# A change to a kernel

A Trainium2 kernel in Tile. Each change is traced through the code before it is run; then its result is given, and at the end why.

## The inputs

From the reference program:

~~~python
D_MODEL = 1024
BATCH = 1
SEQ = 256
DEPTH = 1
MOBA_HEAD_DIM = 64
MOBA_HEADS = (D_MODEL // 2) // MOBA_HEAD_DIM
MOBA_WIDTH = MOBA_HEADS * MOBA_HEAD_DIM
MOBA_BLOCK = 256
MOBA_TOPK = 3
Q_BLOCK = 128
GLA_HEADS = 4
GLA_VAL_DIM = (D_MODEL // 2) // GLA_HEADS
GLA_KEY_DIM = GLA_VAL_DIM // 2
GLA_VWIDTH = GLA_HEADS * GLA_VAL_DIM
GLA_KWIDTH = GLA_HEADS * GLA_KEY_DIM
GLA_GATE_RANK = 16
GLA_GATE_TAU = 16.0
GLA_CHUNK = 64
MIX_WIDTH = MOBA_WIDTH + GLA_VWIDTH
IN_COLS = 3 * MOBA_WIDTH + 2 * GLA_KWIDTH + 2 * GLA_VWIDTH + GLA_GATE_RANK
D_FF = 256 * ((8 * D_MODEL // 3 + 255) // 256)
CONV_WIDTH = 3
ROPE_THETA = 10000.0
EPS = 1e-6
kernel_name = "hymba_moba_gla_convglu"
_drawn_inputs = setup_inputs
def setup_inputs(seed: int = 0) -> dict:
    key = jax.random.key(seed)
    ks = jax.random.split(key, 16)
    f32 = jnp.float32
    D, L = D_MODEL, DEPTH
    nrm = lambda k, shape, fan: jax.random.normal(k, shape, f32) * (fan ** -0.5)
    return {
        "x": jax.random.normal(ks[0], (BATCH, SEQ, D), f32),
        "attn_norm_g": 1.0 + 0.02 * jax.random.normal(ks[1], (L, D), f32),
        "w_in": nrm(ks[2], (L, D, IN_COLS), D),
        "w_gate_up": nrm(ks[3], (L, GLA_GATE_RANK, GLA_KWIDTH), GLA_GATE_RANK),
        "b_gate": 0.1 * jax.random.normal(ks[4], (L, GLA_KWIDTH), f32),
        "gla_norm_g": 1.0 + 0.02 * jax.random.normal(ks[5], (L, GLA_HEADS, GLA_VAL_DIM), f32),
        "w_out": nrm(ks[6], (L, MIX_WIDTH, D), MIX_WIDTH),
        "ffn_norm_g": 1.0 + 0.02 * jax.random.normal(ks[7], (L, D), f32),
        "w_ffn_up": nrm(ks[8], (L, D, 2 * D_FF), D),
        "conv_w": nrm(ks[9], (L, CONV_WIDTH, 2 * D_FF), CONV_WIDTH),
        "conv_b": 0.02 * jax.random.normal(ks[10], (L, 2 * D_FF), f32),
        "w_ffn_down": nrm(ks[11], (L, D_FF, D), D_FF),
        "final_norm_g": 1.0 + 0.02 * jax.random.normal(ks[12], (D,), f32),
    }
def setup_inputs(seed=0):
    import zlib
    import numpy as np
    out = dict(_drawn_inputs(seed))
    spreads = {}
    factors = {'attn_norm_g': 2.83,
     'b_gate': 3.184,
     'gla_norm_g': 6.462,
     'ffn_norm_g': 4.105,
     'conv_b': 4.192,
     'final_norm_g': 2.892}
    for name, (base, spread) in spreads.items():
        noise = np.random.default_rng([zlib.crc32(name.encode()), seed]).standard_normal(out[name].shape)
        drawn = base * np.exp(spread * noise) if base else spread * noise
        out[name] = __import__('jax').numpy.asarray(drawn.astype(out[name].dtype))
    for name, factor in factors.items():
        out[name] = (out[name] * factor).astype(out[name].dtype)
    return out
~~~

## The kernel

This version passes the check below.

~~~python
from contextlib import ExitStack
import numpy as np
import concourse.bass as bass
import concourse.tile as tile
from concourse import mybir
from concourse._compat import with_exitstack
F32 = mybir.dt.float32
F32R = mybir.dt.float32r
I32 = mybir.dt.int32
AF = mybir.ActivationFunctionType
ALU = mybir.AluOpType
D = 1024
S = 256
KT = 8
HM, HD = 8, 64
HG, DK, DV = 4, 64, 128
RANK = 16
WARM = 7
TAU = 16.0
DFF = 2816
NP = DFF // 128
EPS = 1e-6
NG = 256 + RANK + 256
LEVELS = [1, 2, 4, 8, 16, 32]
P_FG, P_BG, P_CW, P_CB = 0, 8, 10, 10 + 3 * 2 * NP
NPAR = P_CB + 2 * NP
@with_exitstack
def trunk_kernel(ctx: ExitStack, tc: tile.TileContext, xT_d, wG_d, w5_d, wo_d, up_d, dn_d,
                 par_d, gla_g_d, fin_g_d, wgu_d, cos_d, sin_d, causal_d, lvl_d, ident_d, out_d):
    nc = tc.nc
    V, A, T, DMA = nc.vector, nc.scalar, nc.tensor, nc.sync
    ctx.enter_context(tc.manual_schedule(engines={mybir.EngineType.PE}))
    const = ctx.enter_context(tc.tile_pool(name="const", bufs=1))
    ring = ctx.enter_context(tc.tile_pool(name="ring", bufs=1))
    main = ctx.enter_context(tc.tile_pool(name="main", bufs=1))
    ps_acc = ctx.enter_context(tc.tile_pool(name="ps_acc", bufs=4, space=bass.MemoryType.PSUM))
    ps_att = ctx.enter_context(tc.tile_pool(name="ps_att", bufs=4, space=bass.MemoryType.PSUM))
    def acc():
        return ps_acc.tile([128, 512], F32, name="acc")
    def att():
        return ps_att.tile([128, 512], F32, name="att")
    A.preload_act_table_set("natural_log_exp_and_others")
    par = const.tile([128, NPAR], F32, name="par")
    cos = const.tile([128, S], F32, name="cos")
    sin = const.tile([128, S], F32, name="sin")
    lvl = const.tile([128, len(LEVELS), 32], F32, name="lvl")
    ident = const.tile([128, 128], F32, name="ident")
    id64 = const.tile([128, 64], F32, name="id64")
    wgu = const.tile([RANK, 256], F32, name="wgu")
    ones = const.tile([128, 128], F32R, name="ones")
    eps = const.tile([128, 1], F32, name="eps")
    one = const.tile([128, 1], F32, name="one")
    nc.gpsimd.memset(one, 1.0)
    nc.gpsimd.memset(eps, EPS)
    warm = const.tile([128, 128], F32, name="warm", tag="warm")
    V.memset(warm, 0.0)
    V.tensor_scalar(ones, warm, 1.0, None, op0=ALU.add)
    wp = att()
    def warming(n, w):
        for _ in range(n):
            T.matmul(wp[:, :w], warm, warm[:, :w], start=True, stop=True)
    warming(WARM, 128)
    RAW, SPL = 4, 3
    class Slot:
        def __init__(self, src, n, pieces=1):
            self.src, self.n, self.piece = src, n, n // pieces
        def load(self):
            self.raw = ring.tile([128, 2048], F32, name="raw", bufs=RAW)
            for a in range(0, self.n, self.piece):
                DMA.dma_start(self.raw[:, a:a + self.piece], self.src[:, a:a + self.piece])
        def alloc(self):
            self.hi = ring.tile([128, 2048], F32R, name="hi", bufs=SPL)
            self.lo = ring.tile([128, 2048], F32R, name="lo", bufs=SPL)
        def split_hi(self, a, b):
            A.activation(self.hi[:, a:b], self.raw[:, a:b], AF.Copy)
        def split_lo(self, a, b):
            V.tensor_sub(self.lo[:, a:b], self.raw[:, a:b], self.hi[:, a:b])
            if b == self.n:
                load_next()
        def split(self, a, b):
            self.split_hi(a, b)
            self.split_lo(a, b)
        def view(self, w):
            k = self.n // w
            return (self.hi[:, :self.n].rearrange("p (k w) -> p k w", k=k),
                    self.lo[:, :self.n].rearrange("p (k w) -> p k w", k=k))
    def mm3(out, sh, sl, mh, ml, first, last, **kw):
        T.matmul(out, sh, mh, start=first, stop=False, **kw)
        T.matmul(out, sh, ml, start=False, stop=False, **kw)
        T.matmul(out, sl, mh, start=False, stop=last, **kw)
    steps = [(g, k) for g in range(3) for k in range(2)] + [(g, k) for g in range(3) for k in range(2, 8)]
    steps += [(g, k) for g in range(3, 6) for k in range(8)]
    slots = []
    for n in range(4):
        slots.append(Slot(wG_d[:, 2 * n:2 * n + 2, :].rearrange("p k w -> p (k w)"), 2 * NG))
        if n == 0:
            slots += [Slot(w5_d[g, 0][:, :1024], 1024, 2 - g) for g in range(2)]
    for g in range(2):
        slots += [Slot(w5_d[g, 0][:, 1024:], 1024), Slot(w5_d[g, 1], 2048, 2 - g)]
    for g in range(2, 5):
        for h in range(2):
            slots.append(Slot(w5_d[g, h], 2048))
    where = {}
    for k in range(KT):
        where[0, k] = (0, 3, 4, 5)[k // 2], k % 2
        for g in (1, 2):
            where[g, k] = ((g, k), (4 + 2 * g, k - 2), (5 + 2 * g, k - 4))[min(k // 2, 2)]
        for g in range(3, 6):
            where[g, k] = 10 + 2 * (g - 3) + k // 4, k % 4
    for kh in range(2):
        for jg in range(2):
            slots.append(Slot(wo_d[kh, jg], 2048))
    ups = []
    for i in range(NP):
        ups.append(Slot(up_d[i], 2048))
    items = slots + ups
    nload = [0]
    def load_next():
        if nload[0] < len(items):
            items[nload[0]].load()
            nload[0] += 1
    xg = main.tile([128, KT + KT * S], F32, name="xg")
    pag = xg[:, :KT]
    xT = xg[:, KT:].rearrange("p (k t) -> p k t", k=KT)
    ah = main.tile([128, KT, S], F32R, name="ah", tag="ah")
    al = main.tile([128, KT, S], F32R, name="al", tag="al")
    xsqs = main.tile([128, KT, S], F32, name="xsqs", tag="mh")
    ml = main.tile([128, KT, S], F32R, name="ml")
    rsx = main.tile([128, 8], F32, name="rsx")
    slots[0].raw = ring.tile([128, 2048], F32, name="raw", bufs=RAW)
    def load_x(k0, k1):
        a, b = (KT + S * k0 if k0 else 0), KT + S * k1
        DMA.dma_start(xg[:, a:b], xT_d[:, a:b])
    load_x(0, 1)
    for a, b in ((0, 272), (272, NG), (NG, 2 * NG)):
        DMA.dma_start(slots[0].raw[:, a:b], slots[0].src[:, a:b])
        if b == NG:
            load_x(1, 2)
    nload[0] = 1
    load_next()
    load_next()
    load_x(2, 4)
    load_next()
    load_x(4, 8)
    def xsplit(k):
        A.activation(ah[:, k], xT[:, k], AF.Copy, scale=pag[:, k:k + 1])
        V.scalar_tensor_tensor(al[:, k], xT[:, k], pag[:, k:k + 1], ah[:, k],
                               op0=ALU.mult, op1=ALU.subtract)
    def rsqrt_t(r, ss, n, tmp, between=lambda: None):
        v, t = tmp
        V.tensor_scalar(v, ss, 1.0 / n, EPS, op0=ALU.mult, op1=ALU.add)
        A.activation(t, ss, AF.Ln, scale=1.0 / n, bias=eps)
        A.activation(r, t, AF.Exp, scale=-0.5)
        between()
        V.tensor_mul(t, r, r)
        V.scalar_tensor_tensor(t, t, -0.5, v, op0=ALU.mult, op1=ALU.mult)
        V.scalar_tensor_tensor(r, t, 1.5, r, op0=ALU.add, op1=ALU.mult)
    ap_ = ctx.enter_context(ExitStack())
    at = ap_.enter_context(tc.tile_pool(name="attn", bufs=1))
    gqk = at.tile([128, 2, NG], F32, name="gqk")
    gqT = at.tile([128, 2, S], F32, name="gqT")
    gkT = at.tile([128, 2, S], F32, name="gkT")
    gk1 = at.tile([128, 2, S], F32, name="gk1")
    q1 = at.tile([128, 256], F32, name="q1")
    dec = [at.tile([128, 512 >> i], F32, name=f"dec{i}") for i in range(7)]
    q128 = at.tile([128, 2, 64], F32, name="q128")
    k128 = at.tile([128, 2, 64], F32, name="k128")
    ATd = at.tile([128, 8, 64], F32, name="ATd")
    AT = at.tile([128, 8, 128], F32, name="ATf")
    AT01 = at.tile([128, 4, 128], F32, name="AT01")
    wgs = at.tile([128, 256], F32R, name="wgs")
    lrs = at.tile([128, 2, 8, RANK], F32R, name="lrs")
    lrT = at.tile([128, S], F32R, name="lrT")
    nc.gpsimd.memset(AT[64:128, :, 0:64], 0.0)
    nc.gpsimd.memset(wgs.bitcast(F32), 0.0)
    nc.gpsimd.memset(lrs.bitcast(F32), 0.0)
    mqT = at.tile([128, 4, S], F32, name="mqT")
    mkT = at.tile([128, 4, S], F32, name="mkT")
    mv = at.tile([128, 2, 512], F32, name="mv")
    gv = at.tile([128, 2, 512], F32, name="gv")
    gr = at.tile([128, 2, 512], F32, name="gr")
    glag = at.tile([128, 512], F32, name="glag")
    sm = at.tile([128, 64], F32, name="sm")
    causal = at.tile([128, 384], F32, name="causal")
    def rstd(tt):
        return rsx[:, tt:tt + 1]
    st = {}
    HALVES = (slice(0, 64), slice(64, 128))
    def xsq(n):
        A.activation(xsqs[:, 2 * n:2 * n + 2], xT[:, 2 * n:2 * n + 2], AF.Square)
    def xadd(n):
        V.tensor_add(xsqs[:, 0:2], xsqs[:, 0:2], xsqs[:, 2 * n:2 * n + 2])
    def xsum():
        s1 = at.tile([128, S], F32, name="s1")
        V.tensor_add(s1, xsqs[:, 0], xsqs[:, 1])
        st["s1"] = s1
        st["mh"] = main.tile([128, KT, S], F32R, name="mh", tag="mh")
    def xnorm(between):
        p = st["G"][0][1][:, 256:258]
        for tt in range(2):
            T.matmul(p[:, tt:tt + 1], st["s1"][:, tt * 128:(tt + 1) * 128], one,
                     start=True, stop=True)
        rsqrt_t(rsx[:, 0:2], p, D, (rsx[:, 4:6], rsx[:, 6:8]), between)
    def xrow():
        p = att()
        for tt in range(2):
            T.matmul(p[:, tt * 128:(tt + 1) * 128], rstd(tt).to_broadcast([128, 128]), ident,
                     is_transpose=True, start=True, stop=True)
        for t in (cos, sin):
            V.tensor_mul(t, t, p[:, :S])
    def g_evac(tt):
        a, b = st["G"][tt]
        A.activation(gqk[:, tt, 0:272], a[:, :272], AF.Copy, scale=rstd(tt))
        A.activation(gqk[:, tt, 272:528], b[:, :256], AF.Copy, scale=rstd(tt))
    def g_wgs():
        for i in range(2):
            A.activation(wgs[32 * i:32 * i + RANK], wgu, AF.Copy)
        for i in range(2, 4):
            V.tensor_sub(wgs[32 * i:32 * i + RANK], wgu, wgs[0:RANK])
    def g_lr_split():
        lr = gqk[:, :, None, 256:272].to_broadcast([128, 2, 2, RANK])
        l4 = lrs.rearrange("p a (n two z) r -> p a n two z r", two=2, z=2)[:, :, :, :, 0]
        V.tensor_copy(l4[:, :, :, 0], lr)
        V.tensor_sub(l4[:, :, :, 1], lr, l4[:, :, :, 0])
    def g_transpose_lr():
        p = att()
        for tt in range(2):
            T.transpose(p[:, tt * 128:(tt + 1) * 128].bitcast(F32R), lrs[:, tt].rearrange("p n r -> p (n r)"), identr)
        A.activation(lrT, p[:, :S], AF.Copy)
    def g_transpose(which):
        p = att()
        o, dst, sc = ((0, gqT, DK ** -0.5), (272, gkT, 1.0))[which]
        for pr in range(2):
            for tt in range(2):
                c = pr * S + tt * 128
                T.transpose(p[:, c:c + 128], gqk[:, tt, o + pr * 128:o + (pr + 1) * 128], ident)
        A.activation(dst.rearrange("p a t -> p (a t)"), p, AF.Copy, scale=sc)
        if which:
            A.activation(gk1.rearrange("p a t -> p (a t)"), p, AF.Copy)
    def g_diag():
        dgp = at.tile([128, 2, 256], F32, name="e", bufs=2)
        V.scalar_tensor_tensor(dgp, gqk[:, :, 0:256], DK ** -0.5, gqk[:, :, 272:528],
                               op0=ALU.mult, op1=ALU.mult)
        V.tensor_add(id64, ident[:, 0:64], ident[:, 64:128])
        dg = at.tile([128, 2, 2, 2], F32, name="dg")
        for tt in range(2):
            V.tensor_reduce(dg[:, :, tt, :], dgp[:, tt].rearrange("p (a h d) -> p a h d", a=2, h=2),
                            axis=mybir.AxisListType.X, op=ALU.add)
        st["dg"] = dg.rearrange("p a b c -> p (a b c)")
    def g_diag2(i0):
        for i in range(i0, i0 + 4):
            A.activation(ATd[:, i], id64, AF.Copy, scale=st["dg"][:, i:i + 1])
    def g_gate_mm():
        st["z"] = [att()[:, :S] for _ in range(2)]
        for pr in range(2):
            T.matmul(st["z"][pr], wgs[:, pr * 128:(pr + 1) * 128], lrT, start=True, stop=True)
    def g_gate():
        z = st["z"]
        e = at.tile([128, 512], F32, name="e", bufs=2)
        mn = at.tile([128, 512], F32, name="d")
        for pr in range(2):
            b = par[:, P_BG + pr:P_BG + pr + 1]
            A.activation(e[:, pr * S:(pr + 1) * S], z[pr], AF.Abs, bias=b)
            V.tensor_scalar(mn[:, pr * S:(pr + 1) * S], z[pr], b, 0.0, op0=ALU.add, op1=ALU.min)
        A.activation(e, e, AF.Exp, scale=-1.0)
        A.activation(e, e, AF.Ln, bias=1.0)
        st["mn"], st["ln"] = mn, e
    def g_decay():
        V.tensor_sub(st["mn"], st["mn"], st["ln"])
        A.activation(dec[0], st["mn"], AF.Exp, scale=1.0 / TAU)
    gqf = gqT.rearrange("p a t -> p (a t)")
    gkf = gkT.rearrange("p a t -> p (a t)")
    def two(x, b):
        return x.rearrange("p (n two b) -> p n two b", two=2, b=b)
    def lvl_u(l):
        b = LEVELS[l]
        if l == 0:
            V.tensor_mul(q1, two(gqf, 1)[:, :, 1, 0], two(dec[0], 1)[:, :, 1, 0])
            V.tensor_mul(two(gqf, 1)[:, :, 0, 0], two(gqf, 1)[:, :, 0, 0], two(dec[0], 1)[:, :, 0, 0])
            return
        c = b // 2
        dc = two(dec[l - 1], 1)
        n = 512 // b
        q = q1.rearrange("p (n c) -> p n c", c=1) if l == 1 else two(gqf, c)[:, :, 1]
        V.tensor_mul(two(gqf, c)[:, :, 1], q, dc[:, :, 0].to_broadcast([128, n, c]))
        V.tensor_mul(two(gkf, c)[:, :, 0], two(gkf, c)[:, :, 0], dc[:, :, 1].to_broadcast([128, n, c]))
        V.tensor_mul(dec[l], dc[:, :, 0, 0], dc[:, :, 1, 0])
    def lvl_u64():
        c = 32
        dc = two(dec[5], 1)
        V.tensor_mul(two(gqf, c)[:, :, 1], two(gqf, c)[:, :, 1], dc[:, :, 0].to_broadcast([128, 8, c]))
        V.tensor_mul(two(gkf, c)[:, :, 0], two(gkf, c)[:, :, 0], dc[:, :, 1].to_broadcast([128, 8, c]))
        V.tensor_mul(dec[6], dc[:, :, 0, 0], dc[:, :, 1, 0])
        d6 = dec[6].rearrange("p (a b c) -> p a b c", a=2, b=2)
        V.tensor_mul(q128, gqT[:, :, 192:256], d6[:, :, 1, 0:1].to_broadcast([128, 2, 64]))
        V.tensor_mul(k128, gkT[:, :, 0:64], d6[:, :, 0, 1:2].to_broadcast([128, 2, 64]))
    def keep(l):
        return (q1, gk1.rearrange("p a t -> p (a t)")) if l == 0 else (st["s1"], dec[0])
    def lvl_keep():
        q, k = keep(1)
        A.activation(q.rearrange("p (n b) -> p n b", b=2), two(gqf, 2)[:, :, 1], AF.Copy)
        A.activation(k, gkf, AF.Copy)
    def lvl_c(l, p, c):
        b = LEVELS[l]
        for g in range(4):
            for j in range(2):
                for h in range(2):
                    ps = slice(64 * h, 64 * h + 64)
                    a = g * 128 + 64 * j
                    if l < 2:
                        q, k = keep(l)
                        q = q[ps, a // 2:a // 2 + 32]
                    else:
                        q, k = two(gqf[ps, a:a + 64], b)[:, :, 1], gkf
                    T.matmul(p[h][64 * j:64 * j + 64, c + 32 * g:c + 32 * g + 32], k[ps, a:a + 64], q,
                             start=True, stop=True)
        st["lv", l] = (p, c)
    def lvl_d_(l):
        b = LEVELS[l]
        p, c = st["lv", l]
        n = 32 // b
        for h in range(2):
            o = ATd.rearrange("p (g h) (n two b) -> p g h n two b", h=2, two=2, b=b)[:, :, h, :, 1, :]
            m = lvl[:, l].bitcast(I32).rearrange("p (n b) -> p n b", b=b)[:, None].to_broadcast([128, 4, n, b])
            V.copy_predicated(o, m, p[h][:, c:c + 128].rearrange("p (g n b) -> p g n b", g=4, b=b))
    def lvl_first():
        p = [att() for _ in range(2)]
        for l in range(2):
            lvl_c(l, p, 128 * l)
    def lvl_join():
        A.activation(AT[64:128, :, 64:128], ATd[64:128], AF.Copy)
        A.activation(AT[0:64, :, 0:64], ATd[0:64], AF.Copy)
    def lvl_last():
        p = [att() for _ in range(2)]
        for g in range(4):
            for h in range(2):
                ps = slice(64 * h, 64 * h + 64)
                c = 64 * (g % 2)
                T.matmul(p[h][HALVES[g // 2], c:c + 64], gkf[ps, g * 128:g * 128 + 64],
                         gqf[ps, g * 128 + 64:(g + 1) * 128], start=True, stop=True)
        for pr in range(2):
            for t, q in enumerate((gqT[:, pr, 128:192], q128[:, pr])):
                for j, k in enumerate((k128[:, pr], gkT[:, pr, 64:128])):
                    for h in range(2):
                        ps = slice(64 * h, 64 * h + 64)
                        c = 128 + pr * 128 + 64 * t
                        T.matmul(p[h][64 * j:64 * j + 64, c:c + 64], k[ps], q[ps], start=True, stop=True)
        st["last"] = p
    def lvl_last_d():
        for h in range(2):
            p = st["last"][h]
            for a in range(2):
                A.activation(AT.rearrange("p (a g h) t -> p a g h t", a=2, h=2)[0:64, a, :, h, 64:128],
                             p[HALVES[a], 0:128].rearrange("p (g t) -> p g t", g=2), AF.Copy)
            A.activation(AT01.rearrange("p (a h) t -> p a h t", h=2)[:, :, h],
                         p[:, 128:384].rearrange("p (a t) -> p a t", a=2), AF.Copy)
    def gv_evac(tt):
        A.activation(gv[:, tt], st["gv"][tt], AF.Copy, scale=rstd(tt))
    def gr_evac(tt):
        A.activation(gr[:, tt], st["r"][tt], AF.Silu, scale=rstd(tt))
    def g_av(tt):
        p = att()
        for h in range(HG):
            pr, hh = divmod(h, 2)
            o = p[:, h * DV:(h + 1) * DV]
            vs = slice(h * DV, (h + 1) * DV)
            if tt == 1:
                T.matmul(o, AT01[:, pr * 2 + hh], gv[:, 0, vs], start=True, stop=False)
            i = (pr * 2 + tt) * 2 + hh
            T.matmul(o, AT[:, i], gv[:, tt, vs], start=(tt == 0), stop=True)
        st["o", tt] = p
    def g_norm(tt):
        p = st["o", tt]
        c = 16 * tt
        jk = at.tile([128, 512], F32, name="e", bufs=2)
        for h in range(HG):
            A.activation(jk[:, h * DV:(h + 1) * DV], p[:, h * DV:(h + 1) * DV], AF.Square,
                         accum_out=sm[:, c + h:c + h + 1])
        rsqrt_t(sm[:, c + 4:c + 8], sm[:, c:c + 4], DV, (sm[:, c + 8:c + 12], sm[:, c + 12:c + 16]))
        y = at.tile([128, 512], F32, name="y", tag="qs", bufs=2)
        for h in range(HG):
            hs = slice(h * DV, (h + 1) * DV)
            V.scalar_tensor_tensor(y[:, hs], p[:, hs], sm[:, c + 4 + h:c + 5 + h], glag[:, hs],
                                   op0=ALU.mult, op1=ALU.mult)
        st["y", tt] = y
    def g_tail():
        for tt in range(2):
            g_norm(tt)
        for tt in range(2):
            gr_evac(tt)
            g_gated(tt)
    def g_gated(tt):
        y = st["y", tt]
        V.tensor_mul(y, y, gr[:, tt])
    def g_out():
        p = [att() for _ in range(2)]
        for tt in range(2):
            for h in range(HG):
                for r, rs in enumerate(HALVES):
                    c = 64 * (HG * tt + h)
                    T.transpose(p[r][:, c:c + 64], st["y", tt][rs, h * 128:(h + 1) * 128], ident[rs, rs])
        for r, rs in enumerate(HALVES):
            pv = p[r].rearrange("p (a h t) -> p a h t", a=2, h=HG)
            hi, lo = (x[:, 4:8].rearrange("p h (a t) -> p a h t", a=2)[:, :, :, rs] for x in (st["mh"], ml))
            A.activation(hi, pv, AF.Copy)
            V.tensor_sub(lo, pv, hi)
    def rope_a(which, n):
        qs = at.tile([128, 512], F32, name="qs", bufs=2)
        for i in range(4):
            a, b = 32 * i, 32 * (i ^ 1)
            A.activation(qs[a:a + 32], st["qk"[which]][n][b:b + 32], AF.Copy)
        st["rope", which, n] = qs.rearrange("p (a t) -> p a t", a=2)
    def rope_b(which, n):
        qs = st["rope", which, n]
        o = (mqT, mkT)[which][:, 2 * n:2 * n + 2]
        p = st["qk"[which]][n].rearrange("p (a t) -> p a t", a=2)
        V.tensor_tensor(o, p, cos[:, None, :].to_broadcast([128, 2, S]), op=ALU.mult)
        V.tensor_tensor(qs, qs, sin[:, None, :].to_broadcast([128, 2, S]), op=ALU.mult)
        V.tensor_add(o, o, qs)
    def mv_evac(tt):
        A.activation(mv[:, tt], st["v"][tt], AF.Copy, scale=rstd(tt))
    def m_scores(pr):
        p = [att() for _ in range(2)]
        lvl_c(pr + 2, p, 384)
        for j, qb, c in ((0, 3, 64), (1, 2, 128), (0, 0, 0), (1, 1, 0)):
            n = 64 * (qb + 1)
            for hh in range(2):
                ps = slice(64 * hh, 64 * hh + 64)
                T.matmul(p[hh][64 * j:64 * j + 64, c:c + n], mqT[ps, pr, 64 * qb:64 * qb + 64], mkT[ps, pr, 0:n],
                         start=True, stop=True)
        for hh in range(2):
            st["s", 2 * pr + hh] = p[hh]
    def masks():
        DMA.dma_start(causal[:, 0:128], causal_d[:, 128:256])
        nc.gpsimd.memset(causal[:, 128:320], 0.0)
        nc.gpsimd.memset(causal[64:128, 128:192], -1e30)
        for rs in HALVES:
            nc.gpsimd.tensor_copy(causal[rs, 320:384], causal[rs, rs])
    pes = [at.tile([128, 448], F32, name=f"pe{i}") for i in range(4)]
    for pe in pes:
        nc.gpsimd.memset(pe[64:128, 384:448], 0.0)
    def m_max(h):
        p, pe = st["s", h], pes[h % 4]
        mx = at.tile([128, 8], F32, name="mx", bufs=4)
        for i, (a, b, c) in enumerate(((0, 128, 0), (64, 320, 128))):
            V.tensor_tensor_reduce(pe[:, c:c + b - a], p[:, a:b], causal[:, c:c + b - a], -(HD ** -0.5), 3e38,
                                   ALU.add, ALU.min, mx[:, i:i + 1])
        st["mx", h] = mx
    def m_exp(h):
        pe, mx = pes[h % 4], st["mx", h]
        for i, (a, b) in enumerate(((0, 128), (128, 384))):
            A.activation(pe[:, a:b], pe[:, a:b], AF.Exp, bias=mx[:, i:i + 1], scale=-1.0,
                         accum_out=mx[:, 4 + i:5 + i])
        st["pe", h] = pe
    def m_div(h):
        mx, pe = st["mx", h], st["pe", h]
        V.reciprocal(mx[:, 6:8], mx[:, 4:6])
        A.activation(pe[:, 0:128], pe[:, 0:128], AF.Copy, scale=mx[:, 6:7])
        V.tensor_scalar(pe[:, 128:384], pe[:, 128:384], mx[:, 7:8], None, op0=ALU.mult)
    def m_pt(pr):
        p = [att() for _ in range(2)]
        for h in range(2):
            for c in range(3):
                for r, rs in enumerate(HALVES):
                    a = c * 128 + 64 * (r and c > 0)
                    T.transpose(p[r][:, (3 * h + c) * 64:(3 * h + c) * 64 + 64],
                                st["pe", 2 * pr + h][rs, a:a + 128], ident[rs, rs])
        pt = at.tile([128, 2, 384], F32, name="pt", bufs=4)
        for r in range(2):
            o = pt.rearrange("p h (c t) -> p h c t", c=3)
            i = p[r][:, :384].rearrange("p (h c t) -> p h c t", h=2, c=3)
            A.activation(o[:, :, 0, HALVES[r]], i[:, :, 0], AF.Copy)
            A.activation(o[:, :, 1:, HALVES[1 - r]], i[:, :, 1:], AF.Copy)
        st["pt", pr] = pt
    def m_av(n):
        p = att()
        for pr in (2 * n, 2 * n + 1):
            c = S * (pr % 2)
            for hh in range(2):
                h = 2 * pr + hh
                pt = st["pt", pr][:, hh]
                r = slice(64 * hh, 64 * hh + 64)
                vs = slice(64 * h, 64 * h + 64)
                T.matmul(p[r, c:c + S], mv[:, 0, vs], pt[:, 0:256], start=True, stop=False, skip_group_check=True)
                T.matmul(p[r, c + 128:c + 256], mv[:, 1, vs], pt[:, 256:384],
                         start=False, stop=True, skip_group_check=True)
        mh = st["mh"]
        pv = p.rearrange("p (a t) -> p a t", a=2)
        A.activation(mh[:, 2 * n:2 * n + 2], pv, AF.Copy)
        V.tensor_sub(ml[:, 2 * n:2 * n + 2], pv, mh[:, 2 * n:2 * n + 2])
    plan = {}
    def on(q, f, *a):
        plan.setdefault(q, []).append((f, a))
    def hi(n, *ps):
        for p in ps:
            if p == 0:
                slots[n].alloc()
            slots[n].split_hi(1024 * p, 1024 * p + 1024)
    def lo(n, *ps):
        for p in ps:
            slots[n].split_lo(1024 * p, 1024 * p + 1024)
    def do(*fs):
        for f, *a in fs:
            f(*a)
    for q, f in (
            (2, lambda: do((xsplit, 6), (xsplit, 7), (xsq, 3), (galloc, 6), (ghi, 6), (glo, 6), (ghi, 7), (glo, 7))),
            (4, lambda: do((xadd, 3), (xsum,), (hi, 6, 0), (lo, 6, 0), (hi, 7, 0))),
            (12, lambda: do((g_wgs,), (xnorm, lambda: slots[7].split_lo(0, 512)), (lambda: slots[7].split_lo(512, 1024),), (g_evac, 0), (g_evac, 1), (g_lr_split,), (hi, 7, 1), (lo, 7, 1))),
            (12.5, lambda: do((DMA.dma_start, lvl, lvl_d), (masks,))),
            (13.5, lambda: do((hi, 8, 0))),
            (14.5, lambda: do((g_transpose_lr,), (g_transpose, 0), (g_transpose, 1), (xrow,), (lo, 8, 0), (g_diag,))),
            (15.5, lambda: do((g_gate_mm,), (g_gate,), (hi, 9, 0), (g_decay,), (lo, 9, 0), (hi, 9, 1))),
            (16.5, lambda: do((lvl_u, 0), (lo, 9, 1), (lvl_u, 1))),
            (18, lambda: do((rope_a, 0, 0), (rope_b, 0, 0), (hi, 10, 0), (lo, 10, 0), (rope_a, 0, 1), (rope_b, 0, 1), (hi, 10, 1), (lo, 10, 1))),
            (20, lambda: do((hi, 11, 0), (lo, 11, 0), (hi, 11, 1), (lvl_keep,), (DMA.dma_start, glag, gla_g_d))),
            (24, lambda: do((lvl_u, 2), (rope_a, 1, 0), (rope_b, 1, 0), (lo, 11, 1), (rope_a, 1, 1), (rope_b, 1, 1), (hi, 12, 0), (lo, 12, 0), (g_diag2, 0), (g_diag2, 4))),
            (29, lambda: do((hi, 12, 1), (lvl_first,), (m_scores, 0), (m_max, 0), (m_exp, 0), (m_max, 1), (m_exp, 1), (lvl_d_, 0), (lvl_d_, 1), (lvl_u, 3), (m_div, 0), (m_div, 1), (lvl_d_, 2), (lo, 12, 1), (hi, 13, 0), (lo, 13, 0))),
            (33.5, lambda: do((hi, 13, 1), (m_scores, 1), (m_pt, 0), (m_max, 2), (m_exp, 2), (m_max, 3), (m_exp, 3), (lvl_u, 4), (m_div, 2), (m_div, 3), (lo, 13, 1), (lvl_d_, 3), (mv_evac, 0), (mv_evac, 1), (hi, 14, 0), (lo, 14, 0))),
            (36.5, lambda: do((hi, 14, 1), (m_scores, 2), (m_pt, 1), (m_max, 4), (m_exp, 4), (m_max, 5), (m_exp, 5), (lvl_u, 5), (m_div, 4), (m_div, 5), (lo, 14, 1), (lvl_d_, 4))),
            (37, lambda: do((hi, 15, 0), (lo, 15, 0))),
            (40, lambda: do((hi, 15, 1), (m_scores, 3), (m_pt, 2), (m_max, 6), (m_exp, 6), (m_max, 7), (m_exp, 7), (lvl_u64,), (lvl_d_, 5), (m_div, 6), (m_div, 7), (lvl_join,), (lo, 15, 1))),
            (41, lambda: do((gv_evac, 0), (gv_evac, 1), (hi, 16, 0), (lo, 16, 0))),
            (42, lambda: do((hi, 16, 1), (lo, 16, 1))),
            (45.5, lambda: do((m_pt, 3), (lvl_last,), (lvl_last_d,), (m_av, 0), (m_av, 1), (g_av, 0), (g_av, 1), (hi, 17, 0), (lo, 17, 0), (hi, 17, 1), (lo, 17, 1))),
            (48, lambda: do((g_tail,), (hi, 18, 0), (lo, 18, 0), (hi, 18, 1), (lo, 18, 1))),
            (51, lambda: do((g_out,),)),
            (52, lambda: do((A.preload_act_table_set, "abs_reciprocal_sqrt_and_small"), (hi, 19, 0), (lo, 19, 0), (hi, 19, 1), (lo, 19, 1)))):
        on(q, f)
    ctx.enter_context(tc.manual_schedule(engines={mybir.EngineType.Activation, mybir.EngineType.DVE}))
    def galloc(k):
        if k % 2 == 0:
            slots[where[0, k][0]].alloc()
    def ghi(k):
        slots[where[0, k][0]].split_hi(NG * (k % 2), NG * (k % 2) + NG)
    def glo(k):
        slots[where[0, k][0]].split_lo(NG * (k % 2), NG * (k % 2) + NG)
    slots[0].alloc()
    V.tensor_copy(slots[0].hi[:, :272], slots[0].raw[:, :272])
    xsplit(0)
    slots[0].split_hi(272, NG)
    slots[0].split_lo(0, 272)
    slots[0].split_lo(272, NG)
    xsplit(1)
    slots[0].split(NG, NG + 272)
    slots[0].split(NG + 272, 2 * NG)
    slots[1].alloc()
    slots[1].split(0, 256)
    slots[1].split(256, 512)
    xsq(0)
    slots[1].split(512, 768)
    slots[1].split(768, 1024)
    slots[2].alloc()
    slots[2].split(0, 512)
    slots[2].split(512, 1024)
    for dst, src in ((ident, ident_d), (cos, cos_d), (sin, sin_d), (par, par_d), (wgu, wgu_d)):
        DMA.dma_start(dst, src)
    identr = const.tile([128, 128], F32R, name="identr", tag="warm")
    nc.gpsimd.tensor_copy(identr, ident)
    for k in (2, 4):
        xsplit(k)
        xsplit(k + 1)
        if k > 2:
            xsq(k // 2)
        galloc(k)
        ghi(k)
        glo(k)
        ghi(k + 1)
        glo(k + 1)
        if k == 2:
            xsq(k // 2)
        xadd(k // 2)
    def emit(q):
        for f, a in plan.get(q, []):
            f(*a)
    names = ["G", "q", "k", "v", "gv", "r"]
    for q, (g, k) in enumerate(steps):
        emit(q)
        if k == 0:
            if g == 0:
                st["G"] = [(att(), att()) for _ in range(2)]
            else:
                st[names[g]] = [acc() for _ in range(2)]
        n, kk = where[g, k]
        h_, l_ = slots[n].view(512 if g else NG)
        if g in (1, 2):
            for pr in range(4):
                if pr == 2:
                    emit(q + 0.5)
                cs = slice(pr * 128, pr * 128 + 128)
                o = st[names[g]][pr // 2][:, (pr % 2) * S:(pr % 2 + 1) * S]
                if q < 6:
                    for i, x in enumerate((ah, al)):
                        T.matmul(o, h_[:, kk, cs], x[:, k], start=k == 0 and pr % 2 == 0 and i == 0, stop=False,
                                 skip_group_check=True)
                    continue
                mm3(o, h_[:, kk, cs], l_[:, kk, cs],
                    ah[:, k], al[:, k], k == 0 and pr % 2 == 0, k == KT - 1, skip_group_check=True)
            if q < 6:
                for pr in range(4):
                    T.matmul(st[names[g]][pr // 2][:, (pr % 2) * S:(pr % 2 + 1) * S],
                             l_[:, kk, pr * 128:pr * 128 + 128], ah[:, k], start=False, stop=False,
                             skip_group_check=True)
            continue
        if g == 0:
            for i, (mov, sta) in enumerate(((h_, ah), (h_, al), (l_, ah))):
                if i == 1:
                    emit(q + 0.5)
                for c, (c0, c1) in enumerate(((0, 272), (272, 528))):
                    for tt in range(2):
                        T.matmul(st["G"][tt][c][:, :c1 - c0], sta[:, k, tt * 128:(tt + 1) * 128],
                                 mov[:, kk, c0:c1], start=k == 0 and i == 0, stop=k == KT - 1 and i == 2)
            continue
        for tt in range(2):
            if tt:
                emit(q + 0.5)
            sh = ah[:, k, tt * 128:(tt + 1) * 128]
            sl = al[:, k, tt * 128:(tt + 1) * 128]
            mm3(st[names[g]][tt], sh, sl, h_[:, kk], l_[:, kk], k == 0, k == KT - 1)
    hh_ = main.tile([128, KT, S], F32R, name="hh", tag="ah")
    hl_ = main.tile([128, KT, S], F32R, name="hl", tag="al")
    wacc = [acc() for _ in range(4)]
    def hsum(n):
        V.tensor_add(sqs[:, 0:2], sqs[:, 0:2], sqs[:, n:n + 2])
    for q in range(48, 64):
        ph, j = divmod(q - 48, 8)
        emit(q)
        if q == 56:
            ctx.enter_context(tc.manual_schedule())
        o = wacc[j % 4][:, (j // 4) * S:(j // 4 + 1) * S]
        h_, l_ = slots[16 + 2 * ph + j // 4].view(512)
        cs = slice((j % 4) * 128, (j % 4 + 1) * 128)
        for kk in range(4):
            if kk == 2:
                emit(q + 0.5)
            k = 4 * ph + kk
            mm3(o, h_[:, kk, cs], l_[:, kk, cs], st["mh"][:, k], ml[:, k],
                ph == 0 and kk == 0 and j < 4, ph == 1 and kk == 3, skip_group_check=True)
        if ph == 1:
            if j == 0:
                ap_.close()
                ff = ctx.enter_context(tc.tile_pool(name="ffn", bufs=1, reuse_waits="tile"))
                sqs = ff.tile([128, KT, S], F32, name="sqs", tag="big")
            if j % 4 == 0:
                ups[j // 4].alloc()
            hT = xT
            piece = (j % 4 * 512, j % 4 * 512 + 512) if j < 6 else None
            if piece:
                ups[j // 4].split_hi(*piece)
            V.tensor_add(hT[:, j], o, xT[:, j])
            A.activation(hh_[:, j], hT[:, j], AF.Copy, scale=par[:, P_FG + j:P_FG + j + 1])
            if piece:
                ups[j // 4].split_lo(*piece)
            V.scalar_tensor_tensor(hl_[:, j], hT[:, j], par[:, P_FG + j:P_FG + j + 1], hh_[:, j],
                                   op0=ALU.mult, op1=ALU.subtract)
            if j in (4, 6):
                hsum(j - 2)
            A.activation(sqs[:, j], hT[:, j], AF.Square)
    downs = {}
    def dload(i):
        d = ff.tile([128, D], F32, name="draw", bufs=3)
        DMA.dma_start(d, dn_d[i])
        downs[i] = [d]
    def dhi(i):
        hi = ff.tile([128, D], F32R, name="dhi", bufs=4)
        lo = ff.tile([128, D], F32R, name="dlo", bufs=4)
        A.activation(hi, downs[i][0], AF.Copy)
        downs[i] += [hi, lo]
    def dlo(i):
        d, hi, lo = downs[i]
        V.tensor_sub(lo, d, hi)
    finb = ff.tile([128, D], F32, name="finb")
    rb = ff.tile([128, S], F32, name="rb")
    us = [ff.tile([128, 2, S + 2], F32, name=f"us{i}") for i in range(3)]
    for u in us:
        nc.gpsimd.memset(u[:, :, 0:2], 0.0)
    def ffn_stat():
        p = acc()[:, :S]
        T.matmul(p, ones, s1h, start=True, stop=False)
        T.matmul(p, ones, s1l, start=False, stop=True)
        r, t = sqs[:, 3], sqs[:, 4]
        A.activation(r, p, AF.Abs_reciprocal_sqrt, scale=1.0 / D, bias=eps)
        A.activation(t, r, AF.Square)
        A.preload_act_table_set("silu_and_others")
        V.scalar_tensor_tensor(t, p, D * EPS, t, op0=ALU.add, op1=ALU.mult)
        V.tensor_scalar(t, t, -0.5 / D, 1.5, op0=ALU.mult, op1=ALU.add)
        V.tensor_mul(rb, t, r)
    upo, cv, gg = {}, {}, {}
    SPLIT_BANKS = (0, NP - 1)
    def up_alloc(i):
        if i in SPLIT_BANKS:
            upo[i] = [att()[:, :S], att()[:, :S]]
        else:
            p = att()
            upo[i] = [p[:, :S], p[:, S:], p]
    def up_mm(i, half, ks):
        h_, l_ = ups[i].view(256)
        cs = slice(half * 128, half * 128 + 128)
        for k in ks:
            mm3(upo[i][half], h_[:, k, cs], l_[:, k, cs], hh_[:, k], hl_[:, k], k == 0, k == KT - 1)
    def conv_u(i, a):
        u = us[i % 3]
        if a is None:
            V.tensor_tensor(u[:, :, 2:], upo[i][2].rearrange("p (a t) -> p a t", a=2),
                            rb[:, None, :].to_broadcast([128, 2, S]), op=ALU.mult)
        else:
            V.tensor_mul(u[:, a, 2:], upo[i][a], rb)
    def conv_a(i, a):
        u = us[i % 3]
        if i not in cv:
            cv[i] = ff.tile([128, 2, S], F32, name="c", bufs=3)
        m = a * NP + i
        A.activation(cv[i][:, a], u[:, a, 2:], AF.Identity, bias=par[:, P_CB + m:P_CB + m + 1],
                     scale=par[:, P_CW + 2 * 2 * NP + m:P_CW + 2 * 2 * NP + m + 1])
    def conv_b(i, a):
        c, u = cv[i], us[i % 3]
        m = a * NP + i
        for w in (1, 0):
            wc = P_CW + w * 2 * NP + m
            V.scalar_tensor_tensor(c[:, a], u[:, a, w:w + S], par[:, wc:wc + 1], c[:, a],
                                   op0=ALU.mult, op1=ALU.add)
        if a == 0:
            A.activation(c[:, 0], c[:, 0], AF.Silu)
    def gate_hi(i):
        c = cv[i]
        V.tensor_mul(c[:, 0], c[:, 0], c[:, 1])
        gh = ff.tile([128, S], F32R, name="gh", bufs=4)
        gl = ff.tile([128, S], F32R, name="gl", bufs=4)
        A.activation(gh, c[:, 0], AF.Copy)
        gg[i] = (gh, gl)
    def gate_lo(i):
        gh, gl = gg[i]
        V.tensor_sub(gl, cv[i][:, 0], gh)
    HK = (KT, KT - 2)
    BANKS = (2, 3)
    dacc = {}
    def part(x, tt, n):
        k = HK[tt] * 128
        if n == 2:
            return x[:, k:]
        return x[:, :k].rearrange("p (k a j) -> p a k j", a=2, j=64)[:, n]
    def bank(tt, n):
        return dacc[tt, n] if n == 2 else dacc[tt, n].rearrange("p (k j) -> p k j", j=64)
    def down_mm(i, tt, n):
        gh, gl = gg[i]
        _, hi, lo = downs[i]
        ts = slice(tt * 128, (tt + 1) * 128)
        mm3(bank(tt, n), gh[:, ts], gl[:, ts], part(hi, tt, n), part(lo, tt, n), False, i == NP - 1,
            skip_group_check=True)
    def residuals():
        for tt in range(2):
            k = HK[tt]
            for n in range(BANKS[tt]):
                dacc[tt, n] = (acc() if n < 2 else att())[:, :64 * k if n < 2 else D - 128 * k]
        for k in range(HK[1], KT):
            c = 128 * (k - HK[1])
            T.matmul(dacc[1, 2][:, c:c + 128], hT[:, k, 128:256], ident, is_transpose=True,
                     start=c == 0, stop=False, skip_group_check=True)
        for tt in range(2):
            for k in range(HK[tt]):
                for n, rs in enumerate(HALVES):
                    T.matmul(dacc[tt, n][:, 64 * k:64 * k + 64], hT[rs, k, tt * 128:(tt + 1) * 128],
                             ident[rs, rs], is_transpose=True, start=k == 0, stop=False, skip_group_check=True)
    DOWN = [(tt, n) for tt in range(2) for n in range(BANKS[tt])]
    def hi(n, p):
        if p == 0:
            ups[n].alloc()
        ups[n].split_hi(1024 * p, 1024 * p + 1024)
    def lo(n, p):
        ups[n].split_lo(1024 * p, 1024 * p + 1024)
    def conv_bb(i):
        conv_b(i, 0)
        conv_b(i, 1)
    def ids(i):
        conv_a(i, 0)
        conv_a(i, 1)
    up_alloc(0)
    for ks in (range(KT - 1), (KT - 1,)):
        for half in range(2):
            up_mm(0, half, ks)
    dload(0)
    ups[1].split_hi(1024, 2048)
    hi(2, 0)
    hsum(6)
    s1 = ff.tile([128, S], F32, name="s1")
    V.tensor_add(s1, sqs[:, 0], sqs[:, 1])
    s1h, s1l = (ff.tile([128, S], F32R, name=n, bufs=4) for n in ("gh", "gl"))
    V.tensor_copy(s1h, s1)
    V.tensor_sub(s1l, s1, s1h)
    ups[1].split_lo(1024, 2048)
    hi(2, 1)
    lo(2, 0)
    lo(2, 1)
    dload(1)
    DMA.dma_start(finb, fin_g_d)
    up_alloc(1)
    up_mm(1, 0, range(KT))
    hi(3, 0)
    lo(3, 0)
    hi(3, 1)
    lo(3, 1)
    ffn_stat()
    up_mm(1, 1, range(KT))
    conv_u(0, 0)
    conv_u(0, 1)
    ids(0)
    dload(2)
    up_alloc(2)
    up_mm(2, 0, range(KT))
    hi(4, 0)
    lo(4, 0)
    hi(4, 1)
    up_mm(2, 1, range(KT))
    conv_u(1, None)
    lo(4, 1)
    conv_bb(0)
    dhi(0)
    ids(1)
    gate_hi(0)
    dlo(0)
    gate_lo(0)
    dload(3)
    up_alloc(3)
    up_mm(3, 0, range(KT))
    up_mm(3, 1, range(KT))
    residuals()
    hi(5, 0)
    conv_bb(1)
    conv_u(2, None)
    ids(2)
    lo(5, 0)
    hi(5, 1)
    gate_hi(1)
    dhi(1)
    conv_bb(2)
    gate_lo(1)
    gate_hi(2)
    dhi(2)
    lo(5, 1)
    gate_lo(2)
    dlo(1)
    dlo(2)
    for i in range(4, NP):
        if i < NP - 1:
            dload(i)
        nxt = i + 2 < NP
        up_alloc(i)
        for half in ((0, 1) if i < NP - 1 else (1, 0)):
            up_mm(i, half, range(KT))
        if i < NP - 1:
            for n in ((0, 1) if i == 4 else (i - 3,)):
                for d in DOWN:
                    down_mm(n, *d)
        if nxt:
            hi(i + 2, 0)
        conv_u(i - 1, None)
        ids(i - 1)
        if nxt:
            lo(i + 2, 0)
            hi(i + 2, 1)
        conv_bb(i - 1)
        dhi(i - 1 if i < NP - 1 else i)
        gate_hi(i - 1)
        if nxt:
            lo(i + 2, 1)
        if i == NP - 1:
            conv_u(i, 1)
            conv_a(i, 1)
        gate_lo(i - 1)
        if i < NP - 1:
            dlo(i - 1)
        if i == NP - 2:
            dload(NP - 1)
            dhi(i)
            dlo(i)
    n = NP - 1
    conv_b(n, 1)
    dlo(n)
    conv_u(n, 0)
    conv_a(n, 0)
    conv_b(n, 0)
    gate_hi(n)
    gate_lo(n)
    A.preload_act_table_set("abs_reciprocal_sqrt_and_small")
    for i in range(NP - 4, NP - 1):
        down_mm(i, 0, 0)
        down_mm(i, 0, 1)
    down_mm(NP - 4, 1, 0)
    down_mm(n, 0, 0)
    down_mm(n, 0, 1)
    for i in range(NP - 3, NP):
        down_mm(i, 1, 0)
    for p in (1, 2):
        for i in range(NP - 4, NP):
            down_mm(i, 1, p)
    fin = ff.tile([128, 24], F32, name="fin")
    yy = ff.tile([128, 2, D], F32, name="yy", tag="big")
    for tt in range(2):
        y = yy[:, tt]
        c = 12 * tt
        last = BANKS[tt] - 1
        vn, r, t = (fin[:, c + n:c + n + 1] for n in range(3))
        for n in range(BANKS[tt]):
            d = dacc[tt, n]
            ss, v = (fin[:, c + m + 2 * n:c + m + 2 * n + 1] for m in (5, 6))
            jk = ff.tile([128, 512], F32, name="jk")
            A.activation(jk[:, :d.shape[-1]], d, AF.Square, scale=D ** -0.5, accum_out=ss)
            if n == 0:
                V.tensor_scalar(v, ss, EPS, None, op0=ALU.add)
            elif n < last:
                V.tensor_add(v, ss, vb)
            if n < last:
                vb = v
                V.tensor_mul(part(y, tt, n), bank(tt, n), part(finb, tt, n))
        A.activation(r, ss, AF.Abs_reciprocal_sqrt, bias=vb)
        V.tensor_scalar(vn, ss, vb, -0.5, op0=ALU.add, op1=ALU.mult)
        V.scalar_tensor_tensor(t, r, vn, r, op0=ALU.mult, op1=ALU.mult)
        V.scalar_tensor_tensor(r, t, 1.5, r, op0=ALU.add, op1=ALU.mult)
        rows = out_d[tt * 128:(tt + 1) * 128]
        if tt:
            a = 128 * HK[1]
            V.tensor_scalar(y[:, 512:a], y[:, 512:a], r, None, op0=ALU.mult)
            DMA.dma_start(rows[:, 512:a], y[:, 512:a])
            A.activation(y[:, :256], y[:, :256], AF.Copy, scale=r)
            DMA.dma_start(rows[:, :256], y[:, :256])
            V.scalar_tensor_tensor(y[:, a:], d, r, finb[:, a:], op0=ALU.mult, op1=ALU.mult)
            DMA.dma_start(rows[:, a:], y[:, a:])
            A.activation(y[:, 256:512], y[:, 256:512], AF.Copy, scale=r)
            A.dma_start(rows[:, 256:512], y[:, 256:512])
        else:
            V.scalar_tensor_tensor(part(y, tt, n), bank(tt, n), r, part(finb, tt, n), op0=ALU.mult, op1=ALU.mult)
            A.activation(part(y, tt, 0), part(y, tt, 0), AF.Copy, scale=r)
            DMA.dma_start(rows, y)
def _layout(inputs):
    a = {k: np.asarray(v) for k, v in inputs.items()}
    x = a["x"][0]
    w = a["w_in"][0]
    f = np.ascontiguousarray
    def ktile(m):
        return m.reshape(-1, 128, m.shape[1]).transpose(1, 0, 2)
    xT = f(np.concatenate([a["attn_norm_g"][0].reshape(8, 128).T,
                           ktile(x.T).reshape(128, KT * S)], axis=1))
    wG = f(ktile(np.concatenate([w[:, 1536:1792], w[:, 3072:3088], w[:, 1792:2048]], axis=1)))
    w5 = np.stack([w[:, c:c + 512].reshape(2, 4, 128, 512).transpose(0, 2, 1, 3).reshape(2, 128, 2048)
                   for c in (0, 512, 1024, 2048, 2560)])
    wo = a["w_out"][0].reshape(2, 4, 128, 2, 512).transpose(0, 3, 2, 1, 4).reshape(2, 2, 128, 2048)
    up = a["w_ffn_up"][0].reshape(8, 128, 2, NP, 128).transpose(3, 1, 0, 2, 4).reshape(NP, 128, 2048)
    dn = a["w_ffn_down"][0].reshape(NP, 128, D)
    cols = [a["ffn_norm_g"][0].reshape(8, 128),
            a["b_gate"][0].reshape(2, 128)]
    cols += [a["conv_w"][0, j].reshape(2 * NP, 128) for j in range(3)]
    cols += [a["conv_b"][0].reshape(2 * NP, 128)]
    par = f(np.concatenate(cols, axis=0).T)
    gla_g = f(np.broadcast_to(a["gla_norm_g"][0].reshape(1, 512), (128, 512)))
    fin_g = f(np.broadcast_to(a["final_norm_g"].reshape(1, D), (128, D)))
    inv = (1.0 / (np.float32(10000.0) ** (np.arange(0, HD, 2, dtype=np.float32) / np.float32(HD)))).astype(np.float32)
    ang = np.arange(S, dtype=np.float32)[:, None] * inv[None, :]
    c32, s32 = np.cos(ang.astype(np.float64)), np.sin(ang.astype(np.float64))
    cos = np.concatenate([c32, c32] * 2, axis=1).T.astype(np.float32)
    sin = np.concatenate([-s32, s32] * 2, axis=1).T.astype(np.float32)
    i = np.arange(128)
    causal = np.where(i[:, None] >= i[None, :], 0.0, -1e30).astype(np.float32)
    causal = np.concatenate([np.zeros_like(causal), causal], axis=1)
    lvl = np.zeros((128, len(LEVELS), 32), np.float32)
    j = np.arange(32)
    for n, b in enumerate(LEVELS):
        lvl[:, n] = (i[:, None] % 64 // b) == (2 * (j // b))[None, :]
    return {"xT": xT, "wG": wG, "w5": f(w5), "wo": f(wo), "up": f(up), "dn": f(dn),
            "par": par, "gla_g": gla_g, "fin_g": fin_g, "wgu": f(a["w_gate_up"][0]),
            "cos": f(cos), "sin": f(sin), "causal": causal, "lvl": lvl,
            "ident": np.eye(128, dtype=np.float32)}
def kernel(**inputs):
    import concourse.bacc as _bacc
    from concourse.bass_utils import run_bass_kernel_spmd as _run
    nc = _bacc.Bacc("TRN2", target_bir_lowering=False, num_devices=1)
    arrays, args = {}, []
    for name, a in _layout(inputs).items():
        arrays[f"in_{name}"] = a
        args.append(nc.dram_tensor(f"in_{name}", a.shape, mybir.dt.from_np(a.dtype),
                                   kind="ExternalInput").ap())
    args.append(nc.dram_tensor("out_y", (S, D), F32, kind="ExternalOutput").ap())
    with tile.TileContext(nc) as tc:
        trunk_kernel(tc, *args)
    r = _run(nc, [arrays], core_ids=[0])
    return r.results[0]["out_y"].reshape(1, S, D)
~~~

## The check

Each version is built for the chip and then run in the instruction-level simulator with its race detector on. The run must end, and the outputs must be finite and agree with the reference within bounds. A version can fail by a data race, a semaphore race, a deadlock, NaN or inf, wrong values, a read of memory that it has not written, or a refusal by the build. The simulator fills memory that was never written with NaN and refuses most reads of bytes that still belong to an earlier tile. Tile gives a tile its slot at its first write; tiles of one tag take their slots in the order in which the code first writes them, while other ready work may be reordered; a deadlock over slots is found when the kernel is built.

## Change 1, to the kernel above

~~~diff
--- before.py
+++ after.py
@@ -751,15 +751,14 @@
             k = HK[tt]
             for n in range(BANKS[tt]):
                 dacc[tt, n] = (acc() if n < 2 else att())[:, :64 * k if n < 2 else D - 128 * k]
-        for k in range(HK[1], KT):
-            c = 128 * (k - HK[1])
-            T.matmul(dacc[1, 2][:, c:c + 128], hT[:, k, 128:256], ident, is_transpose=True,
-                     start=c == 0, stop=False, skip_group_check=True)
-        for tt in range(2):
-            for k in range(HK[tt]):
-                for n, rs in enumerate(HALVES):
-                    T.matmul(dacc[tt, n][:, 64 * k:64 * k + 64], hT[rs, k, tt * 128:(tt + 1) * 128],
-                             ident[rs, rs], is_transpose=True, start=k == 0, stop=False, skip_group_check=True)
+        own = [[(dacc[tt, n][:, 64 * k:64 * k + 64], k, tt, k == 0) for tt in range(2) for k in range(HK[tt])]
+               for n in range(2)]
+        both = [[(dacc[1, 2][:, 128 * i + 64 * n:128 * i + 64 * n + 64], HK[1] + i, 1, n == 0 and i == 0)
+                 for i in range(KT - HK[1])] for n in range(2)]
+        for pair in zip(both[0] + own[0], own[1] + both[1]):
+            for rs, (o, k, tt, first) in zip(HALVES, pair):
+                T.matmul(o, hT[rs, k, tt * 128:(tt + 1) * 128], ident[rs, rs], is_transpose=True,
+                         start=first, stop=False, skip_group_check=True)
     DOWN = [(tt, n) for tt in range(2) for n in range(BANKS[tt])]
     def hi(n, p):
         if p == 0:
~~~

### Trace

**Step 1. The diff.** There is one hunk, in `residuals()`.
- Removed: two full transposes (K=128, `ident`) into `dacc[1, 2][:, c:c + 128]`, which were issued first, and the loop of half transposes into `dacc[tt, 0]` and `dacc[tt, 1]`.
- Added: the lists `own` and `both`, and one zipped loop. Every transpose now uses K=64, `hT[rs, ...]` and `ident[rs, rs]`. `dacc[1, 2]` is written in four pieces of 64 columns, from both partition halves.
- Touched: PSUM tiles `dacc[0,0]`, `dacc[0,1]`, `dacc[1,0]`, `dacc[1,1]` (tag `acc`) and `dacc[1,2]` (tag `att`), the `start` flags, and the order on TensorE. Allocations and tags are unchanged.

**Step 2. The lists with numbers.** `HK = (8, 6)` and `KT - HK[1] = 2`.
- `own[n]` has 8 + 6 = 14 entries: `dacc[0,n]` for k=0..7, then `dacc[1,n]` for k=0..5, with `first` at k=0.
- `both[0]`: columns 0:64 (k=6, first=True) and 128:192 (k=7, False).
- `both[1]`: columns 64:128 (k=6, False) and 192:256 (k=7, False).
- Both zipped lists have 16 entries, so `zip` drops nothing.

The first member of each pair uses `rs = 0:64` and comes from an n=0 list. The second uses `rs = 64:128` and comes from an n=1 list. Half and list match throughout.

**Step 3. Issue order.** H0 is rows 0:64 and H1 is rows 64:128.

| Pair | H0 writes | H1 writes |
|---|---|---|
| 0 | `dacc[1,2]` 0:64, start | `dacc[0,1]` k=0, start |
| 1 | `dacc[1,2]` 128:192 | `dacc[0,1]` k=1 |
| 2 | `dacc[0,0]` k=0, start | `dacc[0,1]` k=2 |
| 8 | `dacc[0,0]` k=6 | `dacc[1,1]` k=0, start |
| 10 | `dacc[1,0]` k=0, start | `dacc[1,1]` k=2 |
| 13 | `dacc[1,0]` k=3 | `dacc[1,1]` k=5 |
| 14 | `dacc[1,0]` k=4 | `dacc[1,2]` 64:128 |
| 15 | `dacc[1,0]` k=5 | `dacc[1,2]` 192:256 |

Neighbouring instructions always write different tiles, and so different banks.

**Step 4. Do the values land in the right columns?** `part(x, 1, 2)` is `x[:, 768:]`, so column c of `dacc[1,2]` is feature 768 + c. Partition p of `hT[:, k]` is feature 128k + p.
- k=6, H0 gives features 768..831, written to columns 0:64.
- k=6, H1 gives 832..895, written to 64:128.
- k=7, H0 gives 896..959, written to 128:192.
- k=7, H1 gives 960..1023, written to 192:256.

Tokens are `tt * 128:(tt + 1) * 128` with tt=1, the same 128:256 as before. All 256 columns are written once, and the `own` entries repeat the old index expressions. The layout matches `down_mm` and the final `finb[:, a:]`.

**Step 5. Do the written-bits survive?** The Trainium skill, "PSUM — Partial Sum Buffer", states three things. A `first_mm` matmul clears the bits of its whole bank on the quadrants it writes. A later matmul without it overwrites where the bit is clear. An fp32 transpose sets the bits of its output, whereas 1- and 2-byte transposes do not.
- `dacc[1,2]`: pair 0 has `start=True` with 128 output partitions, which clears all four quadrants. The three later pieces find clear bits on disjoint columns and overwrite.
- No other `start` reaches that bank between pairs 0 and 15, since the starts of pairs 0 (H1), 2, 8 and 10 go to other live tiles.
- For each `own` tile, k=0 is still issued first and k rises.

`hT` is F32, so all bits are set when `down_mm` runs `mm3(..., False, i == NP - 1)`, and the residual is added onto.

**Step 6. Do two row tiles now share one bank?** They do. Before, each bank was written by one half only, or by a full K=128 transpose. Now `dacc[1,2]` receives H0 writes in pairs 0 and 1 and H1 writes in pairs 14 and 15, on the same four quadrants. The same PSUM page warns that different row tiles cannot access one bank at the same time, that software must synchronise them, and that such writes raise a collision or give wrong sums. The question is what orders instruction 3 (pair 1, H0) before instruction 30 (pair 14, H1).

**Step 7. Candidates for that order.**
- Data dependency: the columns are disjoint (0:64 and 128:192 against 64:128 and 192:256), so the two halves write no byte in common. Tile gives two TensorE instructions queue order only, and that is not enough across row tiles in one bank.
- Slot waits: the first writes to the four `acc` tiles may wait for earlier tenants to be released. Those waits concern `wacc` and the `ffn_stat` tile, not the completion of instruction 3.
- Queue order: the Trainium skill, "TensorE: Matmul & The Clock Gate", states that matmuls start and end in program order, while matmuls of different row groups overlap in time. Ending in order alone does not mean instruction 3 ends before instruction 30 starts.
- Intervening work: 26 matmuls lie between them, 13 on each row tile. Instruction 4 (H1) ends after instruction 3 by the in-order rule. Instructions 6, 8, ..., 28 and 30 use the same H1 rows with new stationary data each time. That page says a weight load overlaps a running matmul when the row group differs or when the background buffer is the target, which allows one load ahead. Instruction 30 therefore cannot stream until several earlier H1 matmuls have drained, all of which end after instruction 3.

On the array the two writes are far apart. No semaphore states this. The separation comes from the chain of same-row-tile matmuls.

**Step 8. Neighbours at both ends.** Before pair 0 stands `up_mm(3, 1, range(KT))`, K=128, into another `att` tile. After pair 15 comes `up_mm(4, ...)`, K=128, 48 matmuls into a new `att` tile, and only then `down_mm` touches `dacc`. The removed transposes carried the wait for the `att` slot of `dacc[1,2]` and the read dependency on `hT[:, 6]` and `hT[:, 7]`. Both pass to the new instructions, which name the same tiles.

**Step 9. Slots and legality.** The order of first writes on `acc` changes from (0,0), (0,1), (1,0), (1,1) to (0,1), (0,0), (1,1), (1,0). All four earlier tenants are released by VectorE and ScalarE reads (`V.tensor_add(hT[:, j], o, xT[:, j])`, `V.scalar_tensor_tensor(t, p, D * EPS, ...)`) that precede `residuals()` and need nothing from it. Four tiles fit `bufs=4`, and `dacc[1,2]` takes its `att` slot at the same point as before, so no cycle forms. Operands are SBUF F32 starting at partition 0 or 64, both on the same half, and outputs are 64 fp32 columns within a bank.

**Step 10. Forecast.** Values, written-bits, slots and operands close in steps 4, 5 and 9. The riskiest new access is the H1 write to `dacc[1,2][:, 64:128]` in a bank that H0 wrote earlier. It is closed by `zip(both[0] + own[0], own[1] + both[1])`, which puts a long run of matmuls on both row tiles between the two, under a manual TensorE order. The Trainium skill does not say whether the race detector credits such a chain or demands a semaphore. If it demands one, the failure is a PSUM bank conflict. By the stated in-order behaviour the writes do not overlap, so a pass is forecast, with a data race as the main alternative.

Verdict before the run: it passes the check (chance of passing: 57 in 100).

### Result

The version failed with a data race.

~~~text
PsumBankConflict: PSUM bank conflict (core 0): PE WRITE(att_1902) and the earlier PE WRITE(att_1902) both use PSUM bank 6, partitions 0-31, and nothing orders them: the earlier instruction is PE instruction #1088 and engine PE is only synchronized with PE instructions through #965. PSUM collision: two Tensor Engine matmuls from different row tiles (stationary operands at SBUF partitions 0 and 64, tiling mode 64x128) write the same PSUM bank quadrant (partitions 0-127 and 0-127) without ordering. The PE array runs different row tiles of one tiling mode concurrently; on trn2 this is NRT error 1004 (PSUM_COLLISION) at 4 or more fp32 columns per matmul and silently wrong sums at 1-2 columns.
Prior Instruction I-1905 :  PE Matmult out=[dt.float32@att_1902_set+128:[[512, 128], [1, 64]]] in=[dt.float32@ident_77_set:[[128, 64], [1, 64]], dt.float32@xg_96_set+1928:[[2056, 64], [1, 128]]] start_tensor_calc=False stop_tensor_calc=False is_transpose=True tile_size=(64, 128) tile_position=(0, 0) 
Current Instruction I-1932 :  PE Matmult out=[dt.float32@att_1902_set+64:[[512, 128], [1, 64]]] in=[dt.float32@ident_77_set+8256:[[128, 64], [1, 64]], dt.float32@xg_96_set+133256:[[2056, 64], [1, 128]]] start_tensor_calc=False stop_tensor_calc=False is_transpose=True tile_size=(64, 128) tile_position=(64, 0) 
~~~

## Trying a fix

Step 6 named this pair and step 7 left it to queue order. I-1905, #1088, is pair 1's H0 piece at columns 128:192 of `dacc[1, 2]`; I-1932 is pair 14's H1 piece at 64:128. The `both` pieces can be ordered by a cross-engine wait. A VectorE read between them supplies it without another bank.

~~~diff
--- before.py
+++ after.py
@@ -756,5 +756,7 @@
         both = [[(dacc[1, 2][:, 128 * i + 64 * n:128 * i + 64 * n + 64], HK[1] + i, 1, n == 0 and i == 0)
                  for i in range(KT - HK[1])] for n in range(2)]
-        for pair in zip(both[0] + own[0], own[1] + both[1]):
+        for i, pair in enumerate(zip(both[0] + own[0], own[1] + both[1])):
+            if i == KT - HK[1]:
+                V.tensor_copy(rsx[:, 0:2], dacc[1, 2].rearrange("p (a b) -> p a b", b=128)[:, :, 0])
             for rs, (o, k, tt, first) in zip(HALVES, pair):
                 T.matmul(o, hT[rs, k, tt * 128:(tt + 1) * 128], ident[rs, rs], is_transpose=True,
~~~

The copy reads columns 0 and 128, so VectorE waits for both H0 pieces. Tile serializes two engines in one bank of a tensor, so the H1 pieces wait for VectorE although their columns differ. `rsx` has had its last use in `gr_evac`, so no space is added. The remaining risks are a complaint about reading an unstopped group, though `m_av` already leaves columns unstopped, and a wait that is not credited. Neither seems likely. Chance of passing: 84 in 100.

The patched version passed the check.

The run confirms that the added read leaves no conflict that the check reports; the patched version was not run on a chip. The patch cures the fault and keeps the whole change: the `[:, :, 0]` copy waits for both H0 pieces, and the H1 pieces wait for the copy. It gives up some freedom: VectorE's later work queues behind a copy whose result nothing uses, and pair 14 may wait for VectorE. No other printed place needs mending.

## Why change 1 failed

The rule that decides the case comes from the message and from the Trainium skill, "PSUM — Partial Sum Buffer": writes from different row tiles of one tiling mode into one bank quadrant need synchronisation by software. Before the change, `dacc[1, 2]` was written by transposes over all 128 rows, and each half had its own bank in `dacc[tt, 0]` and `dacc[tt, 1]`.

Harm on a chip is not settled. An overlap would raise status 1004, but matmuls start and end in program order, and 26 lie between this pair.

The trace in hindsight. Steps 6 and 7 found the exact pair, and their counts hold (instructions 3 and 30, with 26 between, 13 per half). Step 7 even recorded "No semaphore states this." The error was to close the suspicion anyway.

"Instruction 30 therefore cannot stream until several earlier H1 matmuls have drained" is an inference about timing, built on an inferred limit of one load ahead.

Step 10 then called the access "closed by `zip(both[0] + own[0], own[1] + both[1])`". That line sets issue distance, not a wait. Step 6 had already cited the rule that software must synchronise row tiles, so the question that step 10 left open about the race detector should have weighed more.

The printed code was enough. `both[0]` and `both[1]` index the same tile `dacc[1, 2]` under different `rs`, on disjoint columns, with no wait between them. The patched version puts a wait exactly there, and no second fault showed.

To carry over. When matmuls or transposes run on different row tiles, as after a split of 128 rows into 64-row halves, check whether each row tile writes its own PSUM tile. If two row tiles of one tiling mode write one bank quadrant, look for a real wait or an explicit drain between them, and do not count spacing in the TensorE queue as one.
